# A change to a kernel

A Trainium2 kernel in raw Bass for eight cores. Each change is traced through the code before it is run; then its result is given, and at the end why.

## The inputs

From the reference program:

~~~python
D_MODEL = 1024
BATCH = 4
SEQ = 4096
DEPTH = 1
CHUNK = 64
LEFT_CHUNKS = 8
BAND = (LEFT_CHUNKS + 1) * CHUNK
D_MIX = D_MODEL
D_ATTN = D_MIX // 2
HEAD_DIM = 64
N_HEADS = D_ATTN // HEAD_DIM
D_CONV = D_MIX - D_ATTN
CONV_GROUPS = 8
CONV_WIDTH = 31
MAX_REL = 128
D_FF = 2816
D_IN = 3 * D_ATTN + 2 * D_CONV
EPS = 1e-6
NEG_INF = -1e30
kernel_name = "hymba_conformer_chunk_attn_conv_block"
def setup_inputs(seed: int = 0) -> dict:
    key = jax.random.key(seed)
    ks = jax.random.split(key, 20)
    L = DEPTH
    f32 = jnp.float32
    def normal(k, shape, scale):
        return jax.random.normal(k, shape, f32) * scale
    def gain(k, shape):
        return 1.0 + 0.02 * jax.random.normal(k, shape, f32)
    return {
        "x": jax.random.normal(ks[0], (BATCH, SEQ, D_MODEL), f32),
        "ffn1_norm": gain(ks[1], (L, D_MODEL)),
        "ffn1_gate": normal(ks[2], (L, D_MODEL, D_FF), D_MODEL ** -0.5),
        "ffn1_up": normal(ks[3], (L, D_MODEL, D_FF), D_MODEL ** -0.5),
        "ffn1_down": normal(ks[4], (L, D_FF, D_MODEL), D_FF ** -0.5),
        "mix_norm": gain(ks[5], (L, D_MODEL)),
        "w_in": normal(ks[6], (L, D_MODEL, D_IN), D_MODEL ** -0.5),
        "rel_bias": normal(ks[7], (L, 2 * MAX_REL + 1, N_HEADS), 0.1),
        "dw_kernel": normal(ks[8], (L, CONV_WIDTH, D_CONV), CONV_WIDTH ** -0.5),
        "dw_bias": normal(ks[9], (L, D_CONV), 0.02),
        "conv_ln_g": gain(ks[10], (L, D_CONV)),
        "conv_ln_b": normal(ks[11], (L, D_CONV), 0.02),
        "w_out": normal(ks[12], (L, D_MIX, D_MODEL), D_MIX ** -0.5),
        "ffn2_norm": gain(ks[13], (L, D_MODEL)),
        "ffn2_gate": normal(ks[14], (L, D_MODEL, D_FF), D_MODEL ** -0.5),
        "ffn2_up": normal(ks[15], (L, D_MODEL, D_FF), D_MODEL ** -0.5),
        "ffn2_down": normal(ks[16], (L, D_FF, D_MODEL), D_FF ** -0.5),
        "final_norm": gain(ks[17], (D_MODEL,)),
    }
~~~

## The kernel

This version passes the check below. Parts that the changes do not touch are left out, as marked.

~~~python
import numpy as np
from collections import namedtuple
from contextlib import ExitStack
import concourse.bass as bass
import concourse.mybir as mybir
from concourse.bass_utils import run_bass_kernel_spmd
F32 = mybir.dt.float32
BF16 = mybir.dt.bfloat16
AF = mybir.ActivationFunctionType
ALU = mybir.AluOpType
D = 1024
DFF = 2816
EPS = 1e-6
HALF = [(0, 12), (12, 10)]
CS_GAIN = 0
CS_DWB = 32
CS_LNG = 64
CS_LNB = 96
CS_RB = 128
CS_N = 136
CC_U = 5
CC_S = 0
CC_I = 80 * CC_U
CC_O = CC_I + 128
CC_N = CC_O + 128
C2_N = 80 * (16 - CC_U)
FB = [[[(1, 2, 0), (1, 2, 0)], [(3, 4), (3, 4)]], [[(0, 1, 2), (1, 2)], [(3, 4), (3, 4)]]]
COLS = [[(384, 512), (0, 512), (0, 512), (0, 512), (0, 512)], [(0, 512), (0, 512), (0, 512), (0, 512), (0, 384)]]
OWN = [(1, 2), (3, 4)]
XS = [0, 1, 2, 0, 1]
HS = [0, 1, 2, 0, 2]
KS = [0, 1, 2, 0, 1]
CSTEPS = [(144, 128), (128, 112)]
CFRONT = [(16, 0), (0, 0)]
HIST = 4
TABLES = 4
CONVS = [[3,3],[2,3]]
AFFINE = [[(3,),(3,)],[(3,),(3,)]]
ENDS = [((0, 256), (256, 512)), ((0, 256), (256, 384))]
STEPS = [
# ... lines 41 to 46 left out
STEPS_FRONT = [
# ... lines 48 to 53 left out
STEPS_SHORT = [
# ... lines 55 to 60 left out
def steps_of(part, b):
    if part == 0 and b == 1:
        return STEPS_FRONT
    if part == 1 and b == 4:
        return STEPS_SHORT
    return STEPS
def step_columns(pieces):
    return min(c for _, _, _, c in pieces), max(c + q1 - q0 for _, q0, q1, c in pieces)
def width(part, b):
    return COLS[part][b][1] - COLS[part][b][0]
def blk(b):
    return (b - 1) % 2
ADDED = {(0, 0, 3): 7, (0, 0, 4): 5, (0, 2, 2): 4, (0, 2, 4): 4, (0, 1, 1): 6, (0, 1, 3): 6, (0, 3, 1): 6, (0, 3, 3): 6,
         (1, 0, 2): 4, (1, 0, 3): 7, (1, 0, 4): 5, (1, 2, 2): 4, (1, 2, 4): 4, (1, 1, 1): 6, (1, 1, 3): 6, (1, 3, 1): 6,
         (1, 3, 3): 6}
LAG = 2
EARLY = [[4,4],[4,6]]
AHEAD = [[7, 7], [4, 4]]
SHARE = [[[3, 2, 2, 2], [3, 2, 2, 2]], [[3, 3, 3, 3], [2, 2, 1, 1]]]
SPOTS = [4, 4, 1, 3, 0, 2]
# ... lines 81 to 85 left out
    def scores(upto):
        nonlocal nq
        while nq < min(upto, len(steps)):
            out.append(("qk",) + steps[nq])
            nq += 1
# ... lines 91 to 116 left out
def added(part, w, b):
    return ADDED.get((part, w, b), 0)
def make_plan(part):
    P = []
    fa, fb, fc = FB[part][0][0]
    def gu(f, b, pc, f2):
        if part == 0 and b == 0 and f2 == 1:
            return
        P.append(("gu", f, b, pc, f2))
        P.append(("gs", f, b, pc, f2))
        P.append(("gm", f, b, pc, f2))
    def sq(w, b, *kcs):
        for k in kcs:
            P.append(("sq", w, b, k))
            if 0 < k < added(part, w, b):
                P.append(("sa", w, b, k))
    def st(w, b, *kcs):
        P.extend(("st", w, b, k) for k in kcs if k >= added(part, w, b) - 1)
    def rs(w, b):
        P.append(("rs", w, b))
    def ap(w, b, *kcs):
        P.extend(("ap", w, b, k) for k in kcs)
    def ffn(sb, f):
        bs = FB[part][sb][f]
        if sb == 0 and f == 0:
            gu(0, fa, 0, 0)
            gu(0, fa, 0, 1)
            sq(0, fb, 0, 1, 2, 3)
            gu(0, fa, 1, 0)
            st(0, fb, 0, 1, 2, 3)
            sq(0, fb, 4, 5, 6, 7)
            P.append(("tl",))
            P.append(("gu", 0, fa, 1, 1))
            st(0, fb, 4, 5, 6, 7)
            rs(0, fb)
            P.extend([("gv", 0, fa, 1, 1), ("gs", 0, fa, 1, 1)])
            ap(0, fb, *range(8))
            P.append(("gm", 0, fa, 1, 1))
            for pc in range(2):
                for f2 in range(2):
                    if part == 0 and pc == 0:
                        sq(0, fc, *range(4 * f2, 4 * f2 + 4))
                    gu(0, fb, pc, f2)
                    if part == 0 and pc == 0:
                        st(0, fc, *range(4 * f2, 4 * f2 + 4))
                    if part == 0 and (pc, f2) == (0, 1):
                        rs(0, fc)
                    if part == 0 and (pc, f2) == (1, 0):
                        ap(0, fc, *range(8))
            if part == 0:
                for pc in range(2):
                    for f2 in range(2):
# ... lines 169 to 173 left out
            for b in (fa, fb) if part == 1 else ():
                for f2 in range(2):
# ... lines 176 to 180 left out
                    k += 4
                    if k == 8:
                        rs(0, fc)
                    if k == 12:
                        ap(0, fc, *range(8))
            for pc in range(3 if part == 1 else 0):
                for f2 in range(2):
                    gu(0, fc, pc, f2)
# ... lines 189 to 256 left out
    def dn(f, b, hf, dg, dm2):
        if part == 0 and b == 0 and dm2 == 0:
            return
        P.append(("dn", f, b, hf, dg, dm2))
        P.append(("rr", f, b, hf, dg, dm2))
# ... lines 262 to 321 left out
        def stats(n):
            nonlocal k
            for t, i in norm[k:k + n]:
                P.append(("th", t, i))
                if (t, i) == (0, 7):
                    P.append(("rt", 0))
            k += n
# ... lines 329 to 357 left out
    def uc(b, c):
        P.extend([("uc", b, c), ("us", b, c), ("um", b, c)])
# ... lines 360 to 448 left out
        P.extend(x for piece in norm[done:] for x in piece)
# ... lines 450 to 486 left out
    def norm_pieces(sb):
        out = []
        for i in range(4):
            out += [[("ls", sb, i)], [("lx", sb, i)]]
            if i > 0:
                out[-2].append(("lc", sb, i - 1))
            if i in AFFINE[part][sb]:
                out.append([("lg", sb, i)])
            elif CFRONT[part][sb]:
                out[-1].append(("lg", sb, i))
        return out + [[("lc", sb, 3)]]
    def conv(sb, n):
        P.extend([("cv", sb, n), ("ce", sb, n), ("cb", sb, n)])
        if n + TABLES < 16:
            P.append(("tb", sb, n + TABLES))
        P.append(("cd", sb, n))
        if n >= 2:
            P.append(("cx", sb, n - 2))
# ... lines 505 to 509 left out
            sq(0, fa, k + 1)
        st(0, fa, k)
        P.append(("wm", 1))
    P.append(("wm", 8))
    rs(0, fa)
    ap(0, fa, *range(8))
    ffn(0, 0)
    mix(0)
    ffn(0, 1)
# ... lines 519 to 523 left out
PLANS = [make_plan(part) for part in range(2)]
def sb_of(b):
    return 0 if b < 3 else 1
Programs = namedtuple("Programs", "pe act dve pool sp")
def build_nc():
    nc = bass.Bass("TRN2", target_bir_lowering=False)
    def din(name, shape):
        return nc.dram_tensor(name, list(shape), F32, kind="ExternalInput").ap()
# ... lines 532 to 537 left out
    cs_d = din("cs", [128, CS_N])
# ... lines 539 to 541 left out
    gmv_d = [[nc.dram_tensor("gmv%d%d" % (sb, i), [128 * 2368], BF16).ap() for i in range(2)] for sb in range(2)]
    cmv_d = [nc.dram_tensor("cmv%d" % sb, [128, 8, 512], BF16).ap() for sb in range(2)]
    cmvM_d = nc.dram_tensor("cmvM", [128, 8, 64], BF16).ap()
    xm_d = nc.dram_tensor("xm", [128, 8, 128], F32).ap()
    part_d = nc.dram_tensor("part", [1, 1], mybir.dt.int32, kind="ExternalInput").ap()
    yout_d = nc.dram_tensor("yout", [5, 128, 4096], F32, kind="ExternalOutput").ap()
    with ExitStack() as es:
        def sb_t(name, shape, dt):
            return es.enter_context(nc.sbuf_tensor(name, list(shape), dt))
        def sem(name):
            return es.enter_context(nc.semaphore(name))
        xres = sb_t("xres", [128, 3, 8, 512], F32)
        gur = sb_t("gur", [128, 3, 4096], BF16)
        dr = sb_t("dr", [128, 6144], BF16)
        kT = sb_t("kT", [128, 3, 4, 512], BF16)
        V = sb_t("V", [128, 3, 4, 4, 192], BF16)
# ... lines 558 to 561 left out
        E = sb_t("E", [128, 8, 384], BF16)
        sq = sb_t("sq", [128, 4, 512], BF16)
        rstd = sb_t("rstd", [128, 2, 512], F32)
        cs = sb_t("cs_sb", [128, CS_N], F32)
# ... lines 566 to 568 left out
        tmp = sb_t("tmp", [128, 2, 512], F32)
        cb2 = sb_t("cb2", [128, 4, 2, 256], BF16)
        sp2 = [es.enter_context(nc.psum_tensor("psS%d" % i, [128, 2, 512], F32)) for i in range(2)]
        pso = [es.enter_context(nc.psum_tensor("psO%d" % i, [128, 512], F32)) for i in range(4)]
        ps = [sp2[0][:, 0, :], sp2[0][:, 1, :], sp2[1][:, 0, :], sp2[1][:, 1, :]] + [t[:, :] for t in pso]
        def carve(off, nbytes, dt):
            a = scr[:, off // 4:(off + nbytes) // 4]
            return a if dt is F32 else a.bitcast(dt)
        AT = carve(0, 36864, BF16).rearrange("p (b f t) -> p b f t", b=3, f=12)
# ... lines 578 to 585 left out
            cb2[:, 2 * i:2 * i + 2, :, :].rearrange("p a i t -> p (a i t)").rearrange("p (h t) -> p h t", h=2) for i in range(2)]
        PN = 6
        sums = cb2[:, :, :, :].rearrange("p a i t -> p (a i t)").bitcast(F32).rearrange("p (i t) -> p i t", i=2)
        rr = carve(33024, 4096, F32).rearrange("p (i t) -> p i t", i=2)
        acc = [xres[:, i, :, :].rearrange("p k t -> p (k t)") for i in (0, 2)]
        coC = [hb[:, i, :, :].rearrange("p k t -> p (k t)") for i in (0, 1)]
        tbl = dr[:, 0:TABLES * 1280].rearrange("p (i d c) -> p i d c", i=TABLES, d=10)
# ... lines 593 to 603 left out
        s_cs = sem("s_cs")
        s_cc = sem("s_cc")
        s_c2 = sem("s_c2")
        s_bias = sem("s_bias")
        s_x = [[sem("s_x%d%s" % (i, p)) for p in "abcd"] for i in range(3)]
        s_g0 = sem("s_g0")
        s_o = [[sem("s_o%d%s" % (i, p)) for p in "ab"] for i in range(3)]
        s_gu = [sem("s_gu%d" % i) for i in range(3)]
        s_d = [sem("s_d%d" % i) for i in range(3)]
# ... lines 613 to 623 left out
        pr_mm = sem("pr_mm")
# ... lines 625 to 633 left out
        a_rs = sem("a_rs")
        a_pr = sem("a_pr")
# ... lines 636 to 647 left out
        v_ap = sem("v_ap")
        v_ah = sem("v_ah")
        v_pr = sem("v_pr")
        v_rr = sem("v_rr")
        v_sa = sem("v_sa")
        v_pj = sem("v_pj")
        v_e1 = sem("v_e1")
# ... lines 655 to 667 left out
        def program(part):
            PLAN = PLANS[part]
            N = {}
# ... lines 671 to 696 left out
            SQUARES = [it for it in PLAN if it[0] in ("sq", "sh")]
            def norm_n(w, b):
                return N["rs", w, b]
            first_of = FB[part][0][0][0]
            front_of = FB[part][0][0][1]
            def wd(b):
                return width(part, b)
            def by_chunk(flat, n):
                return flat[:, 0:32 * n].rearrange("p (h c t) -> p h c t", h=8, c=4)
            def by_half(flat, n):
                return flat[:, 0:32 * n].rearrange("p (i h c t) -> p i h c t", i=2, h=8, c=2)
# ... lines 708 to 712 left out
            def unit_sums(sb, n0, n1):
                n = 2 * csteps[sb]
                if n0 < cunits[sb]:
                    flat = acc[sb][:, n0 * n:n1 * n]
                else:
                    flat = accM[:, (n0 - cunits[sb]) * n:(n1 - cunits[sb]) * n]
                return flat.rearrange("p (r t) -> p r t", t=csteps[sb])
            def sums_of(sb, i):
                n0, n1, k = 4 * i, 4 * i + 4, cunits[sb]
                return [unit_sums(sb, a, b) for a, b in ((n0, min(n1, k)), (max(n0, k), n1)) if a < b]
            def kept(sb, n):
                m = 4 * csteps[sb]
                i = n % ckept[sb]
                return cbl[:, i * m:(i + 1) * m].rearrange("p (i r t) -> p i r t", i=2, r=2)
            def hidden(f, b, kc):
                if part == 0 and b == 0 and f == 1:
                    return hM[:, kc // 2, kc % 2, :]
                return hb[:, HS[b], kc, COLS[part][b][0]:COLS[part][b][1]]
            def resid(f, b, kc):
                if part == 0 and b == 0 and f == 1:
                    return xM[:, kc, :]
                return xres[:, XS[b], kc, COLS[part][b][0]:COLS[part][b][1]]
            def tiles(b):
                return range(COLS[part][b][0] // 128, COLS[part][b][1] // 128)
            def squares_free(h, q):
                key = SQUARES[q]
                if key[0] == "sq" and key[3] < added(part, key[1], key[2]) - 1:
                    h.wait_ge(v_sa, N["sa", key[1], key[2], max(key[3], 1)] + 1)
                else:
                    h.wait_ge(st_mm, N[("st" if key[0] == "sq" else "th",) + key[1:]] + 1)
            def end_chunk(i):
                return (i + 2) % 8
            for i in range(6):
                N["dn", 1, 4, 1, 1 + i // 2, i % 2] = N["dh", i, 1]
            def query(b, j):
                return qM[:, j, :] if b == 0 else qT[:, blk(b), j, 0:wd(b)]
            def evac(h, key):
                key = ("pe",) + key
                h.wait_ge(a_pj if N[key + ("by",)] == "pea" else v_pj, N[key] + 1)
            GU_LOADS = []
            D_LOADS = []
            GU_FREE = []
            D_FREE = []
# ... lines 756 to 769 left out
            GU_SB = 29
            def gu_at(sb, f, pc):
                return GU_SB * sb + 18 * f + pc
            def gu_wait(h, p):
                h.wait_ge(s_gu[p % 3], 16 * (p // 3 + 1))
            def d_wait(h, p):
                h.wait_ge(s_d[p % 3], 16 * (p // 3 + 1))
            def d_buf(p):
                if p % 3 == 2:
                    return gP[:, 0:3072]
                return dr[:, (p % 3) * 3072:(p % 3 + 1) * 3072]
            def values(slot, tt):
                return V[:, slot, tt, :, :].rearrange("p j (x d) -> p j x d", x=3)[:, :, 0:3:2, :]
            def key_tile(b, m):
                return (KS[b - 1], m + 4) if m < 0 else (KS[b], m)
            def pe(h):
                seen = set()
                def first(*key):
                    new = key not in seen
                    seen.add(key)
                    return new
                h.wait_ge(v_set, 1)
                for it in PLAN:
# ... lines 793 to 813 left out
                    elif kind in ("gu", "gv"):
                        f, b, pc, f2 = it[1:]
                        sb = sb_of(b)
                        u = N["gu", f, b, pc, f2]
                        p = gu_at(sb, f, pc)
                        wv = gur[:, p % 3, :].rearrange("p (u k c) -> p u k c", u=2, k=8)
                        if p > 0 and first("gl", p):
                            gu_wait(h, p)
                        if u >= 2:
                            h.wait_ge(v_pr, u - 1)
                        if f == 1 and b == OWN[sb][0] and pc == 0:
                            h.wait_ge(v_wr, N["wr", OWN[sb][1], 5 + 2 * f2] + 1)
                        new = first("gu", f, b)
                        i = norm_n(0 if f == 0 else 2, b)
                        if p == 0 and b == first_of:
                            if f2 == 0:
                                h.wait_ge(s_g0, 16)
                                for half in range(2):
                                    if half == 1:
                                        gu_wait(h, p)
                                    for kc in range(8):
                                        if half == 0:
                                            h.wait_ge(v_ap, 8 * i + kc + 1)
                                        for g2 in range(2):
                                            mm = h.matmul(ps[2 * g2 + half], lhsT=wv[:, half, kc, g2 * 128:(g2 + 1) * 128],
                                                          rhs=hidden(f, b, kc), start=(kc == 0), stop=(kc == 7))
                                            if kc == 7 and g2 <= half:
                                                mm.then_inc(pr_mm, 1 + g2 * half)
                            continue
                        if part == 0 and b == 0:
                            for half in range(2):
                                for g2 in range(2):
                                    for kc in range(8):
                                        if new and half == 0 and g2 == 0:
                                            h.wait_ge(v_ap, 8 * i + kc + 1)
                                        mm = h.matmul(ps[2 * (u % 2) + half][:, g2 * 128:(g2 + 1) * 128],
                                                      lhsT=wv[:, half, kc, g2 * 128:(g2 + 1) * 128], rhs=hidden(f, b, kc),
                                                      start=(kc == 0), stop=(kc == 7), skip_group_check=True)
                                mm.then_inc(pr_mm, 1)
                            continue
                        for half in (1,) if kind == "gv" else (0,) if ("gv",) + it[1:] in N else (0, 1):
                            for kc in range(8):
                                if new and half == 0:
                                    h.wait_ge(v_ap, 8 * i + kc + 1)
                                mm = h.matmul(ps[2 * (u % 2) + half][:, 0:wd(b)], lhsT=wv[:, half, kc, f2 * 128:(f2 + 1) * 128],
                                              rhs=hidden(f, b, kc), start=(kc == 0), stop=(kc == 7))
                            mm.then_inc(pr_mm, 1)
                    elif kind == "dn":
                        f, b, hf, dg, dm2 = it[1:]
# ... lines 863 to 869 left out
                        if first("dn", f, b, hf):
                            h.wait_ge(v_pr, N["gu", f, b, (f0 + nf) // 2 - 1, 1] + 1)
                        if f == 1 and hf == 0 and dg == 0 and dm2 == 0:
                            h.wait_ge(v_oc, 2 * (N["oc", OWN[sb][1], 3] + 1))
# ... lines 874 to 1094 left out
            PJ_USED = {}
# ... lines 1096 to 1100 left out
            DN_BEFORE = [N["rr", 0, 2 if part == 0 else 0, 1, 3, 1] + 1, N["rr", 0, 4, 1, 3, 1] + 1]
            def act(h):
                h.wait_ge(v_set, 1)
                tl = 0
                for it in PLAN:
# ... lines 1106 to 1115 left out
                    elif kind == "sq":
# ... lines 1117 to 1124 left out
                        if q >= 4:
                            squares_free(h, q - 4)
                        h.activation(out=sq[:, q % 4, 0:wd(b)], in_=resid(w // 2, b, kc), func=AF.Square).then_inc(a_sq, 1)
                    elif kind == "sh":
                        t, k = it[1:]
# ... lines 1130 to 1136 left out
                        h.activation(out=sq[:, q % 4, 0:t1 - t0], in_=xres[:, XS[4], end_chunk(k), t0:t1],
                                     func=AF.Square).then_inc(a_sq, 1)
                    elif kind == "rt":
                        t = it[1]
# ... lines 1141 to 1143 left out
                        h.wait_ge(st_mm, N["th", t, TH1[t]] + 1)
                        h.wait_ge(v_ap, 8 * (N["rt", 0] - 1))
                        h.activation(out=rt, in_=ps[6 + i % 2][:, 0:t1 - t0], func=AF.Ln, bias=EPS).then_inc(a_ln, 1)
                        h.wait_ge(a_ln, i + 1)
                        h.activation(out=rt, in_=rt, func=AF.Exp, scale=-0.5).then_inc(a_rs, 1)
                    elif kind == "rs":
                        w, b = it[1:]
                        i = norm_n(w, b)
                        rt = rstd[:, i % 2, 0:wd(b)]
                        h.wait_ge(st_mm, N["st", w, b, 7] + 1)
                        if i >= 2:
                            h.wait_ge(v_ap, 8 * (i - 1))
                        h.activation(out=rt, in_=ps[6 + i % 2][:, 0:wd(b)], func=AF.Ln, bias=EPS).then_inc(a_ln, 1)
                        h.wait_ge(a_ln, i + 1)
                        h.activation(out=rt, in_=rt, func=AF.Exp, scale=-0.5).then_inc(a_rs, 1)
                    elif kind == "gs":
                        f, b, pc, f2 = it[1:]
                        u = N[it]
                        h.wait_ge(pr_mm, 2 * u + 1)
                        if u >= 2:
                            h.wait_ge(v_pr, u - 1)
                        m = 256 if part == 0 and b == 0 else wd(b)
                        h.activation(out=tmp[:, u % 2, 0:m], in_=ps[2 * (u % 2)][:, 0:m], func=AF.Silu).then_inc(a_pr, 1)
                    elif kind == "us":
                        b, c = it[1:]
                        u = N[it]
                        m = (256, 128)[part] if b == 0 else wd(b)
                        h.wait_ge(pr_mm, 2 * u + 2)
                        h.wait_ge(v_pr, u - 1)
                        h.activation(out=tmp[:, u % 2, 0:m], in_=ps[2 * (u % 2) + 1][:, 0:m],
                                     func=AF.Sigmoid).then_inc(a_pr, 1)
                    elif kind == "e2":
                        h.wait_ge(v_e1, 1)
                        h.activation(out=E[:, :, 128:384], in_=stage, func=AF.Exp).then_inc(a_E, 1)
                    elif kind == "pe":
                        b, which, j, k = it[1:]
# ... lines 1180 to 1271 left out
            PJ_BANK = {it[1:4]: it[4] for it in PLAN if it[0] == "pj"}
            def dve(h):
# ... lines 1274 to 1277 left out
                h.memset(V[:, 0, 3 if part == 0 else 0:4, :, 64:128], 1.0)
                h.wait_ge(s_cs, 16)
                for it in PLAN:
                    kind = it[0]
                    if kind == "ap":
                        w, b, kc = it[1:]
                        i = norm_n(w, b)
                        if kc == 0:
                            h.wait_ge(a_rs, i + 1)
                        gain = cs[:, CS_GAIN + w * 8 + kc:CS_GAIN + w * 8 + kc + 1]
                        xc = resid(w // 2, b, kc)
                        dst = xc if w == 3 else hidden(w // 2, b, kc)
                        h.scalar_tensor_tensor(out=dst, in0=xc, scalar=gain, in1=rstd[:, i % 2, 0:wd(b)],
                                               op0=ALU.mult, op1=ALU.mult).then_inc(v_ap, 1)
                    elif kind == "gm":
                        f, b, pc, f2 = it[1:]
                        u = N[it]
                        h.wait_ge(pr_mm, 2 * u + 2)
                        h.wait_ge(a_pr, u + 1)
                        ft = pc * 2 + f2 - (12 if pc >= 6 else 0)
                        if part == 0 and b == 0:
                            h.tensor_tensor(out=AT[:, FB[part][0][f].index(0), ft:ft + 2, 0:128],
                                            in0=ps[2 * (u % 2) + 1][:, 0:256].rearrange("p (f t) -> p f t", f=2),
                                            in1=tmp[:, u % 2, 0:256].rearrange("p (f t) -> p f t", f=2),
                                            op=ALU.mult).then_inc(v_pr, 1)
                            continue
                        h.tensor_tensor(out=AT[:, FB[part][sb_of(b)][f].index(b), ft, 0:wd(b)], in0=ps[2 * (u % 2) + 1][:, 0:wd(b)],
                                        in1=tmp[:, u % 2, 0:wd(b)], op=ALU.mult).then_inc(v_pr, 1)
                    elif kind == "sa":
                        w, b, k = it[1:]
# ... lines 1308 to 1318 left out
                    elif kind == "rr":
# ... lines 1320 to 1322 left out
                        if part == 0 and b == 0:
                            xo = resid(f, b, slice(2 * dg, 2 * dg + 2))
                            h.scalar_tensor_tensor(out=xo, in0=ps[4 + w % 2][:, 0:256].rearrange("p (k t) -> p k t", k=2),
                                                   scalar=0.5, in1=xo, op0=ALU.mult, op1=ALU.add).then_inc(v_rr, 1)
                            continue
                        xo = resid(f, b, dg * 2 + dm2)
# ... lines 1329 to 1536 left out
            def pool(h):
                gi, di = 0, 0
                def gu_load(p):
# ... lines 1540 to 1544 left out
                    if p % GU_SB == 14:
                        h.wait_ge(s_gp[1], 16 * (p // GU_SB + 1))
                    if p == 0:
                        h.dma_start(out=gur[:, 0, 0:2048], in_=GU_LOADS[0][:, 0:2048]).then_inc(s_g0, 16)
                        h.dma_start(out=gur[:, 0, 2048:4096], in_=GU_LOADS[0][:, 2048:4096]).then_inc(s_gu[0], 16)
                        return
                    h.dma_start(out=gur[:, p % 3, :], in_=GU_LOADS[p]).then_inc(s_gu[p % 3], 16)
                def d_load(p):
                    src, cols = D_LOADS[p]
                    if p >= 3:
                        h.wait_ge(*D_FREE[p - 3])
                    if p in (8, 24):
                        h.wait_ge(cv_mm, 16 * (p // 16 + 1))
                    h.dma_start(out=d_buf(p)[:, 0:cols], in_=src).then_inc(s_d[p % 3], 16)
                def gu_loads(n):
                    nonlocal gi
                    for _ in range(n):
                        if gi < 2 * GU_SB:
                            gu_load(gi)
                            gi += 1
                def d_loads(n):
                    nonlocal di
                    for _ in range(n):
                        if di < len(D_LOADS):
                            d_load(di)
                            di += 1
                h.wait_ge(s_x[XS[first_of]][1], 16)
                gu_loads(2)
                h.wait_ge(s_x[XS[front_of]][2], 16)
                if part == 0:
                    h.wait_ge(s_x[0][3], 16)
                gu_loads(1)
                h.dma_start(out=cbf[:, :], in_=cc_d).then_inc(s_cc, 16)
                d_loads(3)
                for sb in range(2):
                    for f in range(2):
# ... lines 1581 to 1591 left out
            def sp(h):
                def load(b, *parts):
                    c0, c1 = COLS[part][b]
                    for p in parts:
                        h.dma_start(out=xres[:, XS[b], 2 * p:2 * p + 2, c0:c1],
                                    in_=xin_d[b, :, 1024 * p:1024 * (p + 1)].rearrange("p (k t) -> p k t", k=2)[:, :, c0:c1]
                                    ).then_inc(s_x[XS[b]][p], 16)
                fa, fb, fc = FB[part][0][0]
                load(fa, 0, 1, 2, 3)
                h.dma_start(out=cs[:, :], in_=cs_d).then_inc(s_cs, 16)
                h.wait_ge(s_gu[0], 16)
                load(fb, 0, 1, 2, 3)
                if part == 1:
                    h.wait_ge(s_gu[1], 16)
                    h.wait_ge(s_x[XS[fb]][3], 16)
                load(fc, 0, 1, 2, 3)
                h.wait_ge(s_gu[2], 16)
                h.dma_start(out=stage.rearrange("p h t -> p (h t)"), in_=bias_d).then_inc(s_bias, 16)
                for it in PLAN:
                    kind = it[0]
                    if kind == "mv":
                        sb, i = it[1:]
                        h.wait_ge(v_pr, N["um", OWN[sb][1], 2 * i + 1] + 1)
                        if sb == 0:
                            h.wait_ge(v_pr, N["um", 0, 2 * i] + 1)
                        else:
                            h.wait_ge(v_hs, 2)
# ... lines 1619 to 1688 left out
            def _(h):
                with h.If(h.value_load(part_d[0:1, 0:1]) == 0):
                    programs[0].pe(h)
                with h.Else():
                    programs[1].pe(h)
            @block.scalar
            def _(h):
                with h.If(h.value_load(part_d[0:1, 0:1]) == 0):
                    programs[0].act(h)
                with h.Else():
                    programs[1].act(h)
            @block.vector
            def _(h):
                with h.If(h.value_load(part_d[0:1, 0:1]) == 0):
                    programs[0].dve(h)
                with h.Else():
                    programs[1].dve(h)
            @block.gpsimd
            def _(h):
                with h.If(h.value_load(part_d[0:1, 0:1]) == 0):
                    programs[0].pool(h)
                with h.Else():
                    programs[1].pool(h)
            @block.sync
            def _(h):
                with h.If(h.value_load(part_d[0:1, 0:1]) == 0):
                    programs[0].sp(h)
                with h.Else():
                    programs[1].sp(h)
    return nc
def _prep_shared(inp):
# ... lines 1720 to 1724 left out
        wd = np.asarray(inp[nm + "_down"], f)[0]
        gu = np.empty((11, 128, 2, 8, 256), f)
# ... lines 1727 to 1751 left out
    cs = np.zeros((128, CS_N), f)
# ... lines 1753 to 1763 left out
    S = np.zeros((16, 8, 32, 40), f)
# ... lines 1765 to 1769 left out
    S = S.reshape(128, 1280)
    cc[:, CC_S:CC_S + 80 * CC_U] = S[:, 0:80 * CC_U]
    cc[:, CC_I:CC_I + 128] = np.repeat(np.repeat(np.eye(16, dtype=f), 8, axis=0), 8, axis=1)
    cc[:, CC_O:CC_O + 128] = np.tile(np.eye(8, dtype=f), (16, 16)) / 512
# ... lines 1774 to 1788 left out
def _place(n):
    t = np.arange(n)
    tok = np.empty(n, np.int64)
    tok[(t // 64) * 64 + (t % 8) * 8 + (t % 64) // 8] = t
    return tok
# ... lines 1794 to 1799 left out
        b, half = c // 2, c % 2
# ... lines 1801 to 1814 left out
_NC_CACHE = {}
# ... lines 1816 to 1824 left out
        b, half = c // 2, c % 2
# ... lines 1826 to 1835 left out
~~~

## The check

Each version is built for the chip and then run in the instruction-level simulator with its race detector on. The run must end, and the outputs must be finite and agree with the reference within bounds. A version can fail by a data race, a semaphore race, a deadlock, NaN or inf, wrong values, a read of memory that it has not written, or a refusal by the build. The simulator fills memory that was never written with NaN and refuses most reads of bytes that still belong to an earlier tile.

## Change 1, to the kernel above

~~~diff
--- before.py
+++ after.py
@@ -34,6 +34,7 @@
 CFRONT = [(16, 0), (0, 0)]
 HIST = 4
 TABLES = 4
+RAW = [(1, 2), (1, 2)]
 CONVS = [[3,3],[2,3]]
 AFFINE = [[(3,),(3,)],[(3,),(3,)]]
 ENDS = [((0, 256), (256, 512)), ((0, 256), (256, 384))]
@@ -123,8 +124,12 @@
         if part == 0 and b == 0 and f2 == 1:
             return
         P.append(("gu", f, b, pc, f2))
-        P.append(("gs", f, b, pc, f2))
-        P.append(("gm", f, b, pc, f2))
+        taken(f, b, pc, f2)
+    def taken(f, b, pc, f2):
+        if f == 0 and b in RAW[part]:
+            P.extend([("gx", f, b, pc, f2), ("gs", f, b, pc, f2), ("gy", f, b, pc, f2), ("gm", f, b, pc, f2)])
+        else:
+            P.extend([("gs", f, b, pc, f2), ("gm", f, b, pc, f2)])
     def sq(w, b, *kcs):
         for k in kcs:
             P.append(("sq", w, b, k))
@@ -139,30 +144,31 @@
     def ffn(sb, f):
         bs = FB[part][sb][f]
         if sb == 0 and f == 0:
-            gu(0, fa, 0, 0)
-            gu(0, fa, 0, 1)
+            P.extend([("gu", 0, fa, 0, 0), ("gu", 0, fa, 0, 1)])
+            P.extend([("gx", 0, fa, 0, 0), ("gs", 0, fa, 0, 0), ("gx", 0, fa, 0, 1), ("gs", 0, fa, 0, 1)])
+            P.append(("tl",))
             sq(0, fb, 0, 1, 2, 3)
-            gu(0, fa, 1, 0)
+            P.append(("gy", 0, fa, 0, 0))
+            P.extend(("ag", 0, fb, k) for k in range(8))
             st(0, fb, 0, 1, 2, 3)
             sq(0, fb, 4, 5, 6, 7)
-            P.append(("tl",))
-            P.append(("gu", 0, fa, 1, 1))
+            P.append(("gu", 0, fb, 0, 0))
             st(0, fb, 4, 5, 6, 7)
             rs(0, fb)
-            P.extend([("gv", 0, fa, 1, 1), ("gs", 0, fa, 1, 1)])
-            ap(0, fb, *range(8))
-            P.append(("gm", 0, fa, 1, 1))
-            for pc in range(2):
-                for f2 in range(2):
-                    if part == 0 and pc == 0:
-                        sq(0, fc, *range(4 * f2, 4 * f2 + 4))
-                    gu(0, fb, pc, f2)
-                    if part == 0 and pc == 0:
-                        st(0, fc, *range(4 * f2, 4 * f2 + 4))
-                    if part == 0 and (pc, f2) == (0, 1):
-                        rs(0, fc)
-                    if part == 0 and (pc, f2) == (1, 0):
-                        ap(0, fc, *range(8))
+            P.append(("gv", 0, fb, 0, 0))
+            P.extend([("gm", 0, fa, 0, 0), ("gy", 0, fa, 0, 1), ("gm", 0, fa, 0, 1)])
+            taken(0, fb, 0, 0)
+            gu(0, fb, 0, 1)
+            for k, (b, f2) in enumerate([(fa, 0), (fa, 1), (fb, 0), (fb, 1)]):
+                if part == 0 and k < 2:
+                    sq(0, fc, *range(4 * k, 4 * k + 4))
+                gu(0, b, 1, f2)
+                if part == 0 and k < 2:
+                    st(0, fc, *range(4 * k, 4 * k + 4))
+                if part == 0 and k == 1:
+                    rs(0, fc)
+                if part == 0 and k == 2:
+                    ap(0, fc, *range(8))
             if part == 0:
                 for pc in range(2):
                     for f2 in range(2):
@@ -181,8 +187,8 @@
                     k += 4
                     if k == 8:
                         rs(0, fc)
-                    if k == 12:
-                        ap(0, fc, *range(8))
+                    if k >= 12:
+                        ap(0, fc, *range(k - 12, k - 8))
             for pc in range(3 if part == 1 else 0):
                 for f2 in range(2):
                     gu(0, fc, pc, f2)
@@ -510,9 +516,9 @@
             sq(0, fa, k + 1)
         st(0, fa, k)
         P.append(("wm", 1))
-    P.append(("wm", 8))
+    P.append(("wm", 4))
     rs(0, fa)
-    ap(0, fa, *range(8))
+    P.extend(("ag", 0, fa, k) for k in range(8))
     ffn(0, 0)
     mix(0)
     ffn(0, 1)
@@ -586,6 +592,7 @@
             cb2[:, 2 * i:2 * i + 2, :, :].rearrange("p a i t -> p (a i t)").rearrange("p (h t) -> p h t", h=2) for i in range(2)]
         PN = 6
         sums = cb2[:, :, :, :].rearrange("p a i t -> p (a i t)").bitcast(F32).rearrange("p (i t) -> p i t", i=2)
+        raw_up = kT[:, 2, :, :].rearrange("p j t -> p (j t)").bitcast(F32).rearrange("p (i t) -> p i t", i=2)
         rr = carve(33024, 4096, F32).rearrange("p (i t) -> p i t", i=2)
         acc = [xres[:, i, :, :].rearrange("p k t -> p (k t)") for i in (0, 2)]
         coC = [hb[:, i, :, :].rearrange("p k t -> p (k t)") for i in (0, 1)]
@@ -606,7 +613,8 @@
         s_c2 = sem("s_c2")
         s_bias = sem("s_bias")
         s_x = [[sem("s_x%d%s" % (i, p)) for p in "abcd"] for i in range(3)]
-        s_g0 = sem("s_g0")
+        s_g0 = [sem("s_g0%s" % p) for p in "abc"]
+        s_g1 = sem("s_g1")
         s_o = [[sem("s_o%d%s" % (i, p)) for p in "ab"] for i in range(3)]
         s_gu = [sem("s_gu%d" % i) for i in range(3)]
         s_d = [sem("s_d%d" % i) for i in range(3)]
@@ -648,6 +656,8 @@
         v_ap = sem("v_ap")
         v_ah = sem("v_ah")
         v_pr = sem("v_pr")
+        v_gx = sem("v_gx")
+        v_gy = sem("v_gy")
         v_rr = sem("v_rr")
         v_sa = sem("v_sa")
         v_pj = sem("v_pj")
@@ -697,6 +707,23 @@
             SQUARES = [it for it in PLAN if it[0] in ("sq", "sh")]
             def norm_n(w, b):
                 return N["rs", w, b]
+            def rstd_of(i):
+                return sums[:, 0, :] if i == 2 else rstd[:, i % 2, :]
+            UNIT = {N[it]: it for it in PLAN if it[0] in ("gu", "uc")}
+            def gate_bank_free(h, u):
+                if u >= 2 and ("gx",) + UNIT[u - 2][1:] in N:
+                    h.wait_ge(v_gx, N[("gx",) + UNIT[u - 2][1:]] + 1)
+                elif u >= 2:
+                    h.wait_ge(v_pr, u - 1)
+            def up_bank_free(h, u):
+                if u >= 2 and ("gy",) + UNIT[u - 2][1:] in N:
+                    h.wait_ge(v_gy, N[("gy",) + UNIT[u - 2][1:]] + 1)
+                elif u >= 2:
+                    h.wait_ge(v_pr, u - 1)
+            def up_done(u):
+                return 2 * u + 2 if u > 1 else u + 3
+            def gate_done(u):
+                return 2 * u + 1 if u > 1 else u + 1
             first_of = FB[part][0][0][0]
             front_of = FB[part][0][0][1]
             def wd(b):
@@ -817,31 +844,34 @@
                         u = N["gu", f, b, pc, f2]
                         p = gu_at(sb, f, pc)
                         wv = gur[:, p % 3, :].rearrange("p (u k c) -> p u k c", u=2, k=8)
-                        if p > 0 and first("gl", p):
+                        if p > 1 and first("gl", p):
                             gu_wait(h, p)
-                        if u >= 2:
-                            h.wait_ge(v_pr, u - 1)
                         if f == 1 and b == OWN[sb][0] and pc == 0:
                             h.wait_ge(v_wr, N["wr", OWN[sb][1], 5 + 2 * f2] + 1)
                         new = first("gu", f, b)
                         i = norm_n(0 if f == 0 else 2, b)
                         if p == 0 and b == first_of:
                             if f2 == 0:
-                                h.wait_ge(s_g0, 16)
                                 for half in range(2):
-                                    if half == 1:
-                                        gu_wait(h, p)
-                                    for kc in range(8):
-                                        if half == 0:
-                                            h.wait_ge(v_ap, 8 * i + kc + 1)
+                                    for k0 in (0, 4):
+                                        if half == 1 and k0 == 4:
+                                            gu_wait(h, p)
+                                        else:
+                                            h.wait_ge(s_g0[2 * half + k0 // 4], 16)
                                         for g2 in range(2):
-                                            mm = h.matmul(ps[2 * g2 + half], lhsT=wv[:, half, kc, g2 * 128:(g2 + 1) * 128],
-                                                          rhs=hidden(f, b, kc), start=(kc == 0), stop=(kc == 7))
-                                            if kc == 7 and g2 <= half:
-                                                mm.then_inc(pr_mm, 1 + g2 * half)
+                                            for kc in range(k0, k0 + 4):
+                                                if half == 0 and g2 == 0:
+                                                    h.wait_ge(v_ap, 8 * i + kc + 1)
+                                                mm = h.matmul(ps[2 * g2 + half], lhsT=wv[:, half, kc, g2 * 128:(g2 + 1) * 128],
+                                                              rhs=hidden(f, b, kc), start=(kc == 0), stop=(kc == 7))
+                                            if k0 == 4:
+                                                mm.then_inc(pr_mm, 1)
                             continue
                         if part == 0 and b == 0:
+                            gate_bank_free(h, u)
                             for half in range(2):
+                                if half == 1:
+                                    up_bank_free(h, u)
                                 for g2 in range(2):
                                     for kc in range(8):
                                         if new and half == 0 and g2 == 0:
@@ -852,6 +882,15 @@
                                 mm.then_inc(pr_mm, 1)
                             continue
                         for half in (1,) if kind == "gv" else (0,) if ("gv",) + it[1:] in N else (0, 1):
+                            if half == 0:
+                                gate_bank_free(h, u)
+                            else:
+                                up_bank_free(h, u)
+                            if p == 1 and first("gl", p, half):
+                                if half == 0:
+                                    h.wait_ge(s_g1, 16)
+                                else:
+                                    gu_wait(h, p)
                             for kc in range(8):
                                 if new and half == 0:
                                     h.wait_ge(v_ap, 8 * i + kc + 1)
@@ -1149,9 +1188,11 @@
                     elif kind == "rs":
                         w, b = it[1:]
                         i = norm_n(w, b)
-                        rt = rstd[:, i % 2, 0:wd(b)]
+                        rt = rstd_of(i)[:, 0:wd(b)]
                         h.wait_ge(st_mm, N["st", w, b, 7] + 1)
-                        if i >= 2:
+                        if i in (3, 4):
+                            h.wait_ge(v_gy, N["gy", 0, RAW[part][i % 2], 10, 1] + 1)
+                        if i >= 4:
                             h.wait_ge(v_ap, 8 * (i - 1))
                         h.activation(out=rt, in_=ps[6 + i % 2][:, 0:wd(b)], func=AF.Ln, bias=EPS).then_inc(a_ln, 1)
                         h.wait_ge(a_ln, i + 1)
@@ -1159,6 +1200,10 @@
                     elif kind == "gs":
                         f, b, pc, f2 = it[1:]
                         u = N[it]
+                        if f == 0 and b in RAW[part]:
+                            h.wait_ge(v_gx, N[("gx",) + it[1:]] + 1)
+                            h.activation(out=tmp[:, u % 2, :], in_=tmp[:, u % 2, :], func=AF.Silu).then_inc(a_pr, 1)
+                            continue
                         h.wait_ge(pr_mm, 2 * u + 1)
                         if u >= 2:
                             h.wait_ge(v_pr, u - 1)
@@ -1287,14 +1332,43 @@
                         gain = cs[:, CS_GAIN + w * 8 + kc:CS_GAIN + w * 8 + kc + 1]
                         xc = resid(w // 2, b, kc)
                         dst = xc if w == 3 else hidden(w // 2, b, kc)
-                        h.scalar_tensor_tensor(out=dst, in0=xc, scalar=gain, in1=rstd[:, i % 2, 0:wd(b)],
+                        h.scalar_tensor_tensor(out=dst, in0=xc, scalar=gain, in1=rstd_of(i)[:, 0:wd(b)],
                                                op0=ALU.mult, op1=ALU.mult).then_inc(v_ap, 1)
+                    elif kind == "ag":
+                        w, b, kc = it[1:]
+                        h.wait_ge(s_x[XS[b]][kc // 2], 16)
+                        h.tensor_scalar(out=hidden(0, b, kc), in0=resid(0, b, kc),
+                                        scalar1=cs[:, CS_GAIN + kc:CS_GAIN + kc + 1], scalar2=None,
+                                        op0=ALU.mult).then_inc(v_ap, 1)
+                    elif kind == "gx":
+                        f, b, pc, f2 = it[1:]
+                        u = N["gu", f, b, pc, f2]
+                        i = norm_n(0, b)
+                        h.wait_ge(a_rs, i + 1)
+                        h.wait_ge(pr_mm, gate_done(u))
+                        if u >= 2:
+                            h.wait_ge(v_pr, u - 1)
+                        h.tensor_tensor(out=tmp[:, u % 2, :], in0=ps[2 * (u % 2)], in1=rstd_of(i), op=ALU.mult).then_inc(v_gx, 1)
+                    elif kind == "gy":
+                        f, b, pc, f2 = it[1:]
+                        u = N["gu", f, b, pc, f2]
+                        h.wait_ge(pr_mm, up_done(u))
+                        if u >= 2:
+                            h.wait_ge(v_pr, u - 1)
+                        h.tensor_tensor(out=raw_up[:, u % 2, :], in0=ps[2 * (u % 2) + 1], in1=rstd_of(norm_n(0, b)),
+                                        op=ALU.mult).then_inc(v_gy, 1)
                     elif kind == "gm":
                         f, b, pc, f2 = it[1:]
                         u = N[it]
+                        ft = pc * 2 + f2 - (12 if pc >= 6 else 0)
+                        if f == 0 and b in RAW[part]:
+                            h.wait_ge(v_gy, N[("gy",) + it[1:]] + 1)
+                            h.wait_ge(a_pr, u + 1)
+                            h.tensor_tensor(out=AT[:, FB[part][0][f].index(b), ft, :], in0=raw_up[:, u % 2, :],
+                                            in1=tmp[:, u % 2, :], op=ALU.mult).then_inc(v_pr, 1)
+                            continue
                         h.wait_ge(pr_mm, 2 * u + 2)
                         h.wait_ge(a_pr, u + 1)
-                        ft = pc * 2 + f2 - (12 if pc >= 6 else 0)
                         if part == 0 and b == 0:
                             h.tensor_tensor(out=AT[:, FB[part][0][f].index(0), ft:ft + 2, 0:128],
                                             in0=ps[2 * (u % 2) + 1][:, 0:256].rearrange("p (f t) -> p f t", f=2),
@@ -1545,8 +1619,13 @@
                     if p % GU_SB == 14:
                         h.wait_ge(s_gp[1], 16 * (p // GU_SB + 1))
                     if p == 0:
-                        h.dma_start(out=gur[:, 0, 0:2048], in_=GU_LOADS[0][:, 0:2048]).then_inc(s_g0, 16)
-                        h.dma_start(out=gur[:, 0, 2048:4096], in_=GU_LOADS[0][:, 2048:4096]).then_inc(s_gu[0], 16)
+                        for q in range(4):
+                            h.dma_start(out=gur[:, 0, 1024 * q:1024 * (q + 1)], in_=GU_LOADS[0][:, 1024 * q:1024 * (q + 1)]
+                                        ).then_inc(s_g0[q] if q < 3 else s_gu[0], 16)
+                        return
+                    if p == 1:
+                        h.dma_start(out=gur[:, 1, 0:2048], in_=GU_LOADS[1][:, 0:2048]).then_inc(s_g1, 16)
+                        h.dma_start(out=gur[:, 1, 2048:4096], in_=GU_LOADS[1][:, 2048:4096]).then_inc(s_gu[1], 16)
                         return
                     h.dma_start(out=gur[:, p % 3, :], in_=GU_LOADS[p]).then_inc(s_gu[p % 3], 16)
                 def d_load(p):
@@ -1569,11 +1648,12 @@
                             d_load(di)
                             di += 1
                 h.wait_ge(s_x[XS[first_of]][1], 16)
-                gu_loads(2)
-                h.wait_ge(s_x[XS[front_of]][2], 16)
-                if part == 0:
-                    h.wait_ge(s_x[0][3], 16)
                 gu_loads(1)
+                h.wait_ge(s_x[XS[front_of]][1], 16)
+                gu_loads(1)
+                h.wait_ge(s_g1, 16)
+                gu_loads(1)
+                h.wait_ge(s_x[0][1], 16)
                 h.dma_start(out=cbf[:, :], in_=cc_d).then_inc(s_cc, 16)
                 d_loads(3)
                 for sb in range(2):
@@ -1597,13 +1677,11 @@
                                     in_=xin_d[b, :, 1024 * p:1024 * (p + 1)].rearrange("p (k t) -> p k t", k=2)[:, :, c0:c1]
                                     ).then_inc(s_x[XS[b]][p], 16)
                 fa, fb, fc = FB[part][0][0]
+                h.dma_start(out=cs[:, :], in_=cs_d).then_inc(s_cs, 16)
                 load(fa, 0, 1, 2, 3)
-                h.dma_start(out=cs[:, :], in_=cs_d).then_inc(s_cs, 16)
-                h.wait_ge(s_gu[0], 16)
+                h.wait_ge(s_g0[1], 16)
                 load(fb, 0, 1, 2, 3)
-                if part == 1:
-                    h.wait_ge(s_gu[1], 16)
-                    h.wait_ge(s_x[XS[fb]][3], 16)
+                h.wait_ge(s_gu[1], 16)
                 load(fc, 0, 1, 2, 3)
                 h.wait_ge(s_gu[2], 16)
                 h.dma_start(out=stage.rearrange("p h t -> p (h t)"), in_=bias_d).then_inc(s_bias, 16)
~~~

### Trace

**1. Hunks in order.**
- New table `RAW = [(1, 2), (1, 2)]`, indexed by part.
- `gu` delegates to `taken`: with `f == 0`, blocks in `RAW[part]` get gx, gs, gy, gm, and others get gs, gm.
- The start of `ffn` pushes gx, gs, gy, gm for fa by hand; ag for fb; a gu/gv pair for fb.
- `ap` of fc is spread; wm 8 becomes 4; ag replaces `ap` for fa.
- `raw_up` is an F32 view of kT slot 2.
- Semaphores: `s_g0` becomes three, plus `s_g1`, `v_gx`, `v_gy`.
- Helpers: `rstd_of` (index 2 lives in `sums`, i.e. cb2), `gate_bank_free`, `up_bank_free`, `up_done`, `gate_done`.
- PE: first unit reordered with new pr_mm increments; bank waits per half.
- ACT: `rs` gets new buffers and waits; `gs` gets a raw form, in place on tmp.
- DVE: ag, gx, gy, and a raw gm.
- Pool: loads 0 and 1 split, waits changed. SP: cs first, waits changed.

**2. Sizes of the views.** kT slot 2 holds 4 × 512 bf16 = 4096 bytes per partition, which is 1024 F32, so `raw_up` is [2, 512]. cb2 holds 4 × 2 × 256 × 2 = 4096 bytes, so `sums[:, 0, :]` is 512 F32. Both fit with no new allocation. gx and gy take one PSUM input and one SBUF input, which meets the Trainium skill's PSUM limit of one PSUM tensor input for a VectorE instruction. The raw gm takes two SBUF inputs.

**3. Load chain: can Pool and SP wait on each other?**
- SP issues cs and fa. Pool waits for fa piece 1, then issues the four quarters of load 0.
- SP waits `s_g0[1]` and loads fb. Pool waits for fb piece 1 and issues load 1 in two halves.
- SP waits `s_gu[1]` and loads fc. Pool waits `s_g1`, issues load 2, then waits `s_x[0][1]`.
- In part 0 slot 0 is fc (block 0), already on its way. In part 1 it is fa.

Each wait has an earlier, independent producer, so no cycle appears here. Every piece has its own semaphore, so a count of 16 means that whole piece.

**4. First unit's increments.** For half 0, k0=4: g2=0 raises pr_mm to 1, g2=1 to 2. For half 1: 3 and 4. `gate_done(0)=1`, `gate_done(1)=2`, `up_done(0)=3`, `up_done(1)=4`. For u=2 the gate gives 5 and the up half 6, matching `2*u+1` and `2*u+2`. Matmuls complete in program order on TensorE, so these counts mean what the helpers say. The half-0 quarters are covered by `s_g0[0]` and `s_g0[1]`; the half-1 quarters by `s_g0[2]` and `gu_wait`. Closed.

**5. Part 0: who is raw?** `FB[0][0][0] = (1, 2, 0)`, so fa=1, fb=2, fc=0. `RAW[0] = (1, 2)` is exactly fa and fb, the two blocks given ag instead of a full norm. The hidden values of fa and fb are x times gain, and gx and gy multiply by rstd.

For unit 0, gx waits a_rs ≥ 1 and pr_mm ≥ 1 and writes tmp[0]. gs takes

`h.wait_ge(v_gx, N[("gx",) + it[1:]] + 1)`

then works in place. gm waits v_gy and a_pr. PE may overwrite bank 0 after v_gx and bank 1 after v_gy, and no later instruction reads those banks, since raw gs and gm read SBUF only. Consistent.

**6. Part 1: is it the same?** `FB[1][0][0] = (0, 1, 2)`, so fa=0, fb=1, fc=2. `RAW[1] = (1, 2)` names fb and fc, not fa and fb. Yet the plan is written by role:

`P.extend([("gx", 0, fa, 0, 0), ("gs", 0, fa, 0, 0), ...`

and `P.extend(("ag", 0, fa, k) for k in range(8))`. Thus block 0 gets ag and gx, while the consumers test `b in RAW[part]`, which is false for block 0. Is that mismatch closed by any other test?

**7. Part 1, unit 0, on ACT and DVE.** Width is 512 (`COLS[1][0] = (0, 512)`), and the `part == 0` branches do not apply.
- DVE gx for (0,0,0,0): waits a_rs ≥ 1 and pr_mm ≥ 1; u=0, so no v_pr wait. It reads bank `ps[0]` and writes `tmp[:, 0, :]`.
- ACT gs for the same unit: `b in RAW[part]` is false. It waits `pr_mm, 2 * u + 1` = 1, nothing else, then reads `ps[2 * (u % 2)][:, 0:m]` = `ps[0]` and writes `tmp[:, 0, 0:512]`.

Does something order them? gs follows rs on ACT, and gx waits for that rs, so both follow the Exp. gs does not wait v_gx; gx does not wait a_pr. The pr_mm ≥ 1 event comes from PE, which waits only for loads and v_ap from ag. Neither access reaches the other through any printed wait. Two engines write the same tmp bytes with nothing ordering them, and both read PSUM bank 0 in the same quadrants. The Trainium skill counts VectorE and ScalarE reads of one bank and quadrant as a collision, reads against reads included. The suspicion stands.

**8. Neighbouring accesses.** Unit 1 repeats it: gx waits pr_mm ≥ 2 and gs waits ≥ 3, on `ps[2]` and tmp[1]; still no v_gx in gs.

PE's next gate matmul (block 1, u=2) passes `gate_bank_free` on v_gx alone, since a gx key exists for block 0. `gate_bank_free` itself does not wait for ACT's unscaled gs, which reads bank 0. Likewise `up_bank_free` releases bank 1 after v_gy, while block 0's gm takes the ordinary path and reads `ps[1]` afterwards.

**9. Values, were the timing harmless.** For block 0, pieces 0 and 1 of part 1, gs computes Silu of a gate product never multiplied by rstd, and gm multiplies the unscaled up product; `gu(0, b, 1, f2)` for block 0 gives no gx at all. Block 2 gets `ap` with rstd and then gx and gy multiply by rstd again. Wrong numbers on part 1 cores follow as well, but later.

**10. Waits in `rs` for i = 3 and 4.** In part 0, index 3 waits gy of block 2 and index 4 that of block 1. In part 1 index 3 waits gy of block 2, pc 10, which exists because block 2 is in `RAW[1]`, so no missing key. Whether that `rs` stands before block 2's late units in the plan depends on lines left out; a hang there is possible and not settled. It would come after step 7.

**11. Weighing.** The part 0 branch, loads and views hold in the printed lines. The part 1 entry of `RAW` does not match the block order that the plan uses. First met is the unordered gx against gs on tmp[0] and bank `ps[0]`, at unit 0 of part 1 cores and independent of schedule, because no wait links them. Wrong values and a possible later hang rank behind. The forecast is a data race reported early on the part 1 program.

Verdict before the run: it fails with a data race (chance of passing: 3 in 100).

### Result

The version failed with a data race.

~~~text
PsumBankConflict: PSUM bank conflict (core 0): DVE READ(psS0) and the earlier Activation READ(psS0) both use PSUM bank 0, partitions 0-31, and nothing orders them: the earlier instruction is Activation instruction #12 and engine DVE is only synchronized with Activation instructions through #11.
Prior Instruction I-19121 : ACT Activation out=[dt.float32@tmp_set:[[1024, 128], [1, 512]]] in=[dt.float32@psS0_set:[[1024, 128], [1, 512]], 0, 1, 0] func=ActivationFunctionType.Silu  update:S[a_pr]++1
Current Instruction I-23219 : DVE TensorTensor out=[dt.float32@tmp_set:[[1024, 128], [1, 512]]] in=[dt.float32@psS0_set:[[1024, 128], [1, 512]], dt.float32@rstd_set:[[1024, 128], [1, 512]]] op=AluOpType.mult  update:S[v_gx]++1
~~~

## Trying a fix

Steps 6 and 7 found it. ACT's Silu, instruction #12, reads `psS0` and writes `tmp` without waiting `v_gx`; DVE's `TensorTensor` is ordered only through #11. `RAW[1] = (1, 2)` must name fa and fb, blocks 0 and 1, which also mends bank release, scaling, and the `rs` waits.

~~~diff
--- before.py
+++ after.py
@@ -35,5 +35,5 @@
 HIST = 4
 TABLES = 4
-RAW = [(1, 2), (1, 2)]
+RAW = [(1, 2), (0, 1)]
 CONVS = [[3,3],[2,3]]
 AFFINE = [[(3,),(3,)],[(3,),(3,)]]
~~~

Block 0 now takes the raw `gs` after `v_gx`, and its `gm` after `v_gy` and `a_pr`; block 2 returns to `ap` and ordinary units. `RAW[1][i % 2]` names fb for index 3 and fa for index 4, matching the reused `rstd` slots. Both raw blocks are 512 wide. Remaining risks are the lifetimes of `raw_up` in `kT` slot 2 and of `sums`, whose other uses rest partly on left-out lines. A pass is likely. Chance of passing: 80 in 100.

The patched version passed the check.

The run confirms that, with `(0, 1)`, the whole program passes the check; the patched version was not run on a chip. The patch cures the fault: block 0's gs now waits for gx and stays out of the bank. Nothing of the change is given up, and no further place needs mending. The single line was tested as a whole, so bank release, scaling and the `rs` waits were not proven apart.

## Why change 1 failed

The rule that decides the case comes from the simulator's message: two engines that use one PSUM bank in the same 32-partition quadrant need an order, reads against reads included.

In the kernel before the change no gx read the gate bank. The gate bank's reader was ACT's gs, and gm followed gs through `a_pr`.

A chip could be harmed: the Trainium skill's PSUM page counts two engines' reads of one bank and quadrant at the same time as a collision, and nothing in the failing version keeps them apart; tmp[0] also has two unordered writers.

The trace in hindsight. The forecast was right, and by the reported cause. Step 6 found the mismatch; step 7 decided it.

Step 3 overstates one thing, harmlessly here: "Every piece has its own semaphore". The last quarter of load 0 raises `s_gu[0]`, which loads 3 and 6 also raise through `s_gu[p % 3]`, and blocks 0 and 3 share slot 0 of `s_x`.

Step 9's wrong values were not run; the patched version lacks that mismatch. Step 10's possible hang rested on left-out lines. In the patched version index 3 waits for block 1 instead, and that run ended; the failing version's case was not run.

To carry over. When a change pushes plan items by role (fa, fb) but lets consumers choose a path from a table of block numbers, evaluate the table for each part and check that every item pair picks the same path, with an order between two engines that use the same bank and quadrant of PSUM, or that write the same bytes.
